# A change to a kernel

A Trainium2 kernel in raw Bass. Each change is traced through the code before it is run; then its result is given, and at the end why.

## The inputs

From the reference program:

~~~python
D_MODEL = 1024
BATCH = 1
SEQ = 256
DEPTH = 2
EPS = 1e-6
HG_HEADS = 4
HG_HEAD_DIM = 128
HG_DIM = HG_HEADS * HG_HEAD_DIM
GLA_HEADS = 4
GLA_DK = 64
GLA_DV = 128
GLA_KDIM = GLA_HEADS * GLA_DK
GLA_VDIM = GLA_HEADS * GLA_DV
GLA_RANK = 16
GLA_TAU = 16.0
LA_CHUNK = 64
NSA_HEADS = 8
NSA_KV_GROUPS = 2
NSA_REP = NSA_HEADS // NSA_KV_GROUPS
NSA_DH = 64
NSA_DIM = NSA_HEADS * NSA_DH
NSA_KV_DIM = NSA_KV_GROUPS * NSA_DH
CMP_STRIDE = 16
CMP_BLK = 2 * CMP_STRIDE
CMP_HID = 128
SLC_BLK = 64
N_SEL = 16
WIN = 512
Q_BLOCK = 128
ROPE_THETA = 500000.0
ROT_DIM = NSA_DH // 4
N_BRANCH = 3
FF_DIM = ((8 * D_MODEL // 3 + 255) // 256) * 256
IN_SPLITS = (HG_DIM, HG_DIM, HG_DIM, HG_DIM,
             GLA_KDIM, GLA_KDIM, GLA_VDIM, GLA_RANK, GLA_VDIM,
             NSA_DIM, NSA_KV_DIM, NSA_KV_DIM, NSA_KV_DIM, NSA_KV_DIM, NSA_KV_DIM, NSA_KV_DIM,
             3 * NSA_HEADS,
             N_BRANCH * D_MODEL)
IN_COLS = sum(IN_SPLITS)
CHUNK = 64
N_ODD = DEPTH // 2
def setup_inputs(seed=0):
    out = dict(first_inputs(seed))
    for name, value in second_inputs(seed + 1).items():
        if name != "x":
            out[name + "_2"] = value
    return out
def setup_inputs(seed=0):
    import zlib
    import numpy as np
    out = dict(_drawn_inputs(seed))
    spreads = {}
    factors = {'hg_lb': 2.908,
     'hg_norm_g': 4.204,
     'gla_norm_g': 3.474,
     'cmp_pos_k': 22.271,
     'pool_scale_2': 3.583,
     'rel_bias_2': 4.864,
     'ssm_conv_b_2': 5.849,
     'ssm_D_2': 3.702,
     'ssm_norm_w_2': 3.419,
     'moe_b_group_2': 17.644,
     'moe_b_expert_2': 22.626,
     'cmp_pos_v': 2.886,
     'norm2_g': 3.132}
    for name, (base, spread) in spreads.items():
        noise = np.random.default_rng([zlib.crc32(name.encode()), seed]).standard_normal(out[name].shape)
        drawn = base * np.exp(spread * noise) if base else spread * noise
        out[name] = __import__('jax').numpy.asarray(drawn.astype(out[name].dtype))
    for name, factor in factors.items():
        out[name] = (out[name] * factor).astype(out[name].dtype)
    return out
~~~

## The kernel

This version passes the check below. Parts that the changes do not touch are left out, as marked.

~~~python
import math
from contextlib import ExitStack, contextmanager
import numpy as np
import concourse.bass as bass
from concourse import mybir
ALU = mybir.AluOpType
ACT = mybir.ActivationFunctionType
F32 = mybir.dt.float32
U32 = mybir.dt.uint32
AX_X = mybir.AxisListType.X
P = 128
T = 256
TT = T // P
D = 1024
KD = D // P
DEPTH = 2
EPS = 1e-6
# ... lines 18 to 39 left out
ATT_H, ATT_DH = 8, 64
# ... lines 41 to 107 left out
def rows(v):
# ... lines 109 to 158 left out
def constants():
# ... lines 160 to 163 left out
    ones = np.ones((P, P), np.float32)
# ... lines 165 to 167 left out
    for base in (0, NSA_DH):
# ... lines 169 to 176 left out
    for base in (0, NSA_DH):
# ... lines 178 to 198 left out
class Count:
    def __init__(self, sem):
        self.sem, self.n, self.base = sem, 0, 0
# ... lines 202 to 204 left out
class InOrder:
    def __init__(self, eng, count):
        self.eng, self.count = eng, count
    def __call__(self, ins):
        ins.then_inc(self.count.sem, self.count.one())
        self.eng.wait_ge(self.count.sem, self.count.n)
class Ring:
    def __init__(self, dram, raw, high, low, raw_full, unit_done, high_done, split):
        self.dram, self.raw, self.high, self.low, self.raw_full = dram, raw, high, low, raw_full
        self.unit_done, self.high_done, self.split = unit_done, high_done, split
        self.place, self.loads, self.limit = 0, [0] * RING, N_UNITS
# ... lines 216 to 224 left out
class Units:
    def __init__(self, ring, n):
        self.ring, self.first, self.n = ring, ring.place, n
        self.done0, self.split0, self.high0 = ring.unit_done.n, ring.split.n, ring.high_done.n
        self.turn = []
        for i in range(n):
            s = (self.first + i) % RING
            ring.loads[s] += 1
            self.turn.append(ring.loads[s])
        self.more = [self.first + i + RING < ring.limit for i in range(n)]
        self.load_more = [self.first + i + 2 * RING < ring.limit for i in range(n)]
        ring.place += n
        ring.unit_done.n += n
        ring.split.n += n
        ring.high_done.n += n
    def done(self, i):
        return self.ring.unit_done.sem, self.done0 + i + 1
# ... lines 242 to 247 left out
    def scalar(self, act, i):
        if self.more[i]:
            s = (self.first + i) % RING
            act.wait_ge(*self.done(i))
            act.wait_ge(self.ring.raw_full[s], 16 * self.turn[i])
            self.ring.round_high(act, s).then_inc(self.ring.high_done.sem, 1)
# ... lines 254 to 267 left out
class Product:
    def __init__(self, units, block0, tiles, kt, banks, token_major=False):
        self.units, self.block0, self.kt, self.banks, self.token_major = units, block0, kt, banks, token_major
        self.pairs = []
        for j in range((tiles + 1) // 2):
            last = block0 + min(2 * (j + 1), tiles) * kt - 1
            if last % BLOCKS == BLOCKS - 1:
                done = units.done(last // BLOCKS)
            else:
                banks.done.n += 1
                done = (banks.done.sem, banks.done.n)
            b = banks.take()
            self.pairs.append((b, banks.reads[b] - 1, done, min(2, tiles - 2 * j)))
# ... lines 281 to 293 left out
    def tensor(self, pe, x, j, only=None, ready=None):
        b, before, done, tiles = self.pairs[j]
# ... lines 296 to 330 left out
class Banks:
    def __init__(self, ps, read, done, first, n):
        self.ps, self.read, self.done, self.first, self.n = ps, read, done, first, n
        self.reads, self.turn = [0] * n, 0
# ... lines 335 to 339 left out
def hybrid_and_moe(nc, stream, const_in, par1_in, lb_in, par2_in, par3_in, ada_in, c_in, bias_in, x_in, out):
    with ExitStack() as everywhere:
# ... lines 342 to 345 left out
        def signal(name):
            counts.append(Count(sem(name)))
            return counts[-1]
        def sb(name, shape, scope=everywhere, dt=F32):
            if dt == F32R and name not in ("high", "low"):
                ahead = (PLACE - nc.sbuf_base) % STEP
                if ahead:
                    scope.enter_context(nc.sbuf_tensor("ahead_of_" + name, [P, ahead // 4], F32))
            tile = scope.enter_context(nc.sbuf_tensor(name, shape, dt))
            short = -((4 * math.prod(shape[1:]) + 31) // 32 * 32) % LINE
            if short:
                scope.enter_context(nc.sbuf_tensor("after_" + name, [P, short // 4], F32))
            return tile
        ps = everywhere.enter_context(nc.psum_tensor("ps", [P, 8, BANK], F32))
# ... lines 360 to 364 left out
        xT = sb("xT", [P, KD, T])
        hh = sb("hh", [P, KD, T], dt=F32R)
        hl = sb("hl", [P, KD, T], dt=F32R)
        h = (hh, hl)
        mod = sb("mod", [P, 2, 48])
        mgain = sb("mgain", [P, 5, KD])
# ... lines 371 to 376 stand in the diff
        par1 = sb("par1", [P, DEPTH, N_PAR1], hybrid)
        first_halves = sb("first_rstd", [P, 4, TT], hybrid)
        def C(name, lo=0, n=None):
            at, w = CONST[name]
            tile, at = (const, at) if at < N_KEPT else (const1, at - N_KEPT)
            return tile[:, at + lo:at + lo + (w - lo if n is None else n)]
# ... lines 383 to 385 left out
        def P2(name):
            at, w = PAR2[name]
            return par2[:, at:at + w]
        def P3(name):
            at, w = PAR3[name]
            return par3[:, at:at + w]
# ... lines 392 to 396 left out
        ident, ones = C("ident"), C("ones")
        ring = Ring(stream, raw, high, low, [sem(f"raw_full{i}") for i in range(RING)], signal("unit_done"),
                    signal("high_done"), signal("unit_split"))
        banks = Banks(ps, [sem(f"bank_read{i}") for i in range(4)], signal("bank_done"), 0, 4)
# ... lines 401 to 405 left out
        dve_step, act_step, pool_step = signal("dve_step"), signal("act_step"), signal("pool_step")
        squares, summed, variance, deviation = (signal(n) for n in ("squares", "summed", "variance", "deviation"))
# ... lines 408 to 417 left out
        def tell(ins, count):
            return ins.then_inc(count.sem, count.one())
        def first_loads(sp):
            for c in range(KD // 2):
                sp.dma_start(xT[:, 2 * c:2 * c + 2, :], x_in[:, 2 * c:2 * c + 2, :]).then_inc(x_loaded[c], 16)
# ... lines 423 to 446 left out
        def square_tiles(act, c):
# ... lines 448 to 455 stand in the diff
            return (hf, hq)[k // 4][:, k % 4, :]
        def square_gained(act, c):
            for k in (2 * c, 2 * c + 1):
                ins = act.activation(gained(k), xT[:, k, :], ACT.Square, scale=P3("final_1")[:, k:k + 1])
# ... lines 460 to 477 stand in the diff
                out = self.out
                for c in range(KD // 2):
                    act.wait_ge(norm_scaled.sem, norm_scaled.base + c + 1)
                    for m in (2 * c, 2 * c + 1):
                        ins = act.activation(out[:, m, :], out[:, m, :], ACT.Identity, bias=self.shift[:, m:m + 1])
                    done(ins)
# ... lines 484 to 530 stand in the diff
        def flat(a):
            return a.rearrange("p a b -> p (a b)")
        class Residual:
            def __init__(self, n_units, kt, x, gate=None):
                self.w, self.n, self.x, self.gate = ring.claim(n_units), n_units, x, gate
                self.prod = Product(self.w, 0, KD, kt, banks)
                self.ready = None
# ... lines 538 to 544 left out
            def scalar(self, act, j):
                for i in self.prod.units_of(j):
                    self.w.scalar(act, i)
                self.prod.after_read(act, j)
# ... lines 549 to 558 left out
        def residual_product(res):
            with new_stage() as block:
# ... lines 561 to 576 left out
                def _(dve):
                    for j in range(KD // 2):
                        units = list(res.prod.units_of(j))
                        for i in units[:-1]:
# ... lines 581 to 588 stand in the diff
                self.gain, self.turn = gain, turn
                self.uh, self.ul, self.staged = buffers
                self.row = stat[:, 2, :]
            def at(self, count, of, n):
                return count.sem, count.base + self.turn * of + n
            def halves(self, n):
                return (self.uh, self.ul) if n < KD // 2 else h
            def weigh(self, dve, n):
                c = n % (KD // 2)
                if n >= 2:
                    dve.wait_ge(*self.at(split_x, KD, n - 1))
# ... lines 600 to 606 left out
            def round(self, act, n):
                c = n % (KD // 2)
                act.wait_ge(*self.at(weighed, KD, n + 1))
                tell(act.copy(self.halves(n)[0][:, 2 * c:2 * c + 2, :], self.staged[:, n % 2, :, :]), rounded_x)
            def split(self, dve, n):
                c = n % (KD // 2)
                xh, xl = self.halves(n)
                dve.wait_ge(*self.at(rounded_x, KD, n + 1))
                tell(dve.tensor_tensor(xl[:, 2 * c:2 * c + 2, :], self.staged[:, n % 2, :, :],
                                       xh[:, 2 * c:2 * c + 2, :].bitcast(F32), ALU.subtract), split_x)
            def early(self, pe, c):
                pe.wait_ge(*self.at(split_x, KD, c + 1))
            def late(self, pe, c):
                pe.wait_ge(*self.at(split_x, KD, KD // 2 + c + 1))
# ... lines 621 to 628 left out
            def spread(self, pe):
                pe.wait_ge(*self.at(rstd_column, 1, 1))
                for t in range(TT):
                    ins = pe.matmul(ps[:, 6, t * P:(t + 1) * P], first_halves[:, 2, t:t + 1].broadcast_to([P, P]), ident,
                                    start=True, stop=True)
                tell(ins, rstd_row)
            def deviation(self, act):
                act.wait_ge(*self.at(variance, 1, 1))
                tell(act.activation(first_halves[:, 1, :], first_halves[:, 0, :], ACT.Sqrt), deviation)
            def column(self, dve):
                dve.wait_ge(*self.at(summed, 1, 1))
                tell(dve.tensor_scalar(first_halves[:, 0, :].unsqueeze(2), ps[:, 4:4 + TT, 0:1], 1.0 / D, EPS, ALU.mult, ALU.add), variance)
                dve.wait_ge(*self.at(deviation, 1, 1))
                tell(dve.reciprocal(first_halves[:, 2, :], first_halves[:, 1, :]), rstd_column)
            def take_row(self, dve):
                dve.wait_ge(*self.at(rstd_row, 1, 1))
# ... lines 645 to 669 left out
            def scalar(self, act, res, product):
                if res is None:
                    first_parameters(act)
                    self.round(act, 0)
                    first_round(act, 0)
                    for j in range(1, KD // 2):
                        self.round(act, j)
                    first_round(act, 1)
                    for j in range(KD // 2):
                        square_tiles(act, j)
                    for j in range(2, RING):
                        first_round(act, j)
                for j in range(KD // 2 if res is not None else 0):
                    res.scalar(act, j)
                    self.round(act, j)
                    square_tiles(act, j)
                self.deviation(act)
                c = KD // 2
                self.round(act, c)
                product(act, 0)
                self.round(act, c + 1)
                product(act, 1)
                if res is None:
                    bounds_exponentials(act)
                    late_parameters(act)
                self.round(act, c + 2)
                self.round(act, c + 3)
                product(act, 2)
                product(act, 3)
# ... lines 699 to 747 left out
        both = [flat(a[:, 12:20, :])[:, 0:16 * 2 * (2 * NCMP + 2)].rearrange("p (j c) -> p j c", j=16) for a in (fh, fl)]
# ... lines 749 to 777 left out
        class Projections:
            def __init__(self):
                self.w = ring.claim(sum(n for _, n in UNITS1[:14]))
                self.pairs, at = [], 0
                for name, n in UNITS1[:14]:
                    prod = Product(self.w, at * BLOCKS, n, KD, banks, name in ("hi", "gv", "nvsw"))
                    self.pairs += [(name, prod, j) for j in range((n + 1) // 2)]
                    at += n
                self.mine = range(0)
# ... lines 787 to 810 left out
            def scalar(self, act, p):
                name, prod, j = self.pairs[p]
                units = self.units(p)
                for i in units[:-1]:
                    self.w.scalar(act, i)
                if name in ("hq", "hog", "gog"):
                    dst = {"hq": hq, "hog": hog, "gog": gog}[name]
                    acc = prod.wait(act, j)
                    act.activation(dst[:, 2 * j:2 * j + 2, :], acc.rearrange("p (m t) -> p m t", m=2), ACT.Silu) \
                        .then_inc(prod.read(j), 1)
                self.w.scalar(act, units[-1])
# ... lines 822 to 879 left out
        def log_sigmoid_tail(act, buf, wait_for, tell_to):
            done = InOrder(act, act_step)
            if wait_for is not None:
# ... lines 883 to 886 left out
        def prepare_hgrn(layer, proj, n):
# ... lines 888 to 891 left out
            with new_stage() as block:
# ... lines 893 to 895 left out
                def normed(pe, c):
                    pe.wait_ge(split_x.sem, split_x.base - KD // 2 + c + 1)
# ... lines 898 to 979 left out
        def linear_attention(q, k, v, g, tiles, dk, gate, gain, branch, proj, plan, n_tail):
# ... lines 981 to 1007 left out
            with new_stage() as block:
# ... lines 1009 to 1012 left out
                def _(dve):
# ... lines 1014 to 1089 left out
                    dve.wait_ge(deviation.sem, deviation.base + 1)
# ... lines 1091 to 1105 left out
                def _(act):
# ... lines 1107 to 1128 left out
                    act.wait_ge(variance.sem, variance.base + 1)
# ... lines 1130 to 1194 left out
        def attention(block, items, q_of, k_of, add_of, weight_of, small, prob, turned, values, act_after,
                      dve_after, beside=None, before=None):
            parts = ((0, P), (P, 3 * P))
            @block.tensor
            def _(pe):
# ... lines 1200 to 1205 left out
                def turn(i):
# ... lines 1207 to 1209 left out
                    for c in range(3):
                        ins = pe.transpose(ps[:, 6 + i % 2, c * P:(c + 1) * P], prob[i % 2][:, c * P:(c + 1) * P], ident)
                    tell(ins, pt_done)
                if before is not None:
                    before(pe)
# ... lines 1215 to 1222 stand in the diff
                    if beside is not None:
                        beside.tensor_item(pe, i)
                    values(pe, i)
            @block.vector
            def _(dve):
                done = InOrder(dve, dve_step)
# ... lines 1229 to 1259 left out
            def _(act):
                def exponentials(i):
                    s = small[:, i % 2, :]
                    act.wait_ge(to_act.sem, to_act.base + i + 1)
                    for t, (lo, hi) in enumerate(parts):
                        ins = act.activation(prob[i % 2][:, lo:hi], prob[i % 2][:, lo:hi], ACT.Exp,
                                             bias=s[:, 2 + t:3 + t], accum_out=s[:, 4 + t:5 + t])
# ... lines 1267 to 1277 left out
        class Mix:
            def __init__(self):
                self.gate, self.branch, self.units = {}, {}, []
                self.mine = range(0)
# ... lines 1282 to 1309 left out
            def scalar(self, act, p):
                n, c = divmod(MIX_ORDER[p], 3)
                w, i = self.units[p]
                if c == 1:
                    acc = self.gate[n].wait(act, 0)
                    if 2 <= n < AHEAD:
                        self.branch[n - 2].after_read(act, 0)
                    act.activation(self.sig(n), acc, ACT.Tanh, scale=0.5).then_inc(self.gate[n].read(0), 1)
                w.scalar(act, i)
            def vector(self, dve, p):
                n, c = divmod(MIX_ORDER[p], 3)
                w, i = self.units[p]
                if c == 2:
# ... lines 1323 to 1328 left out
                    else:
                        part = flat(hq[:, j % 2 * 2:j % 2 * 2 + 2, :])
                        dve.scalar_tensor_tensor(part, self.sig(n), 1.0, acc, ALU.add, ALU.mult).then_inc(self.branch[n].read(0), 1)
# ... lines 1332 to 1347 stand in the diff
        def rope(mix, turns):
# ... lines 1349 to 1381 left out
        def compress(w, mix, turns):
# ... lines 1383 to 1387 left out
            with new_stage() as block:
# ... lines 1389 to 1454 left out
                def _(act):
# ... lines 1456 to 1464 left out
                    for i in range(2):
                        w.scalar(act, 2 * i)
                        act.wait_ge(to_act.sem, to_act.base + i + 3)
                        tell(act.activation(hid[:, i, :], W[:, 2, 64 * i:64 * i + 2 * NCMP], ACT.Gelu_apprx_tanh,
                                            bias=cstat[:, 0, i:i + 1]), to_pe2)
# ... lines 1470 to 1588 left out
        class Modulation:
            def __init__(self, turn, lo, n, scope):
                self.turn, self.lo, self.n = turn, lo, n
                self.rows = sb(f"ada_rows_{turn}", [P, 2, D], scope)
                self.c = sb(f"c_act_{turn}", [P, D], scope)
                self.dealt = self.loads = 0
            def sync(self, sp, upto):
                if self.loads == 0:
                    sp.dma_start(self.c[:, :], c_in).then_inc(c_loaded, 16)
                for i in range(self.loads, min(upto + 2, self.n)):
# ... lines 1599 to 1601 left out
                    sp.dma_start(self.rows[:, i % 2, :], ada_in[self.lo + i, :, :]).then_inc(ada_full[i % 2], 16)
            def scalar(self, act):
                act.wait_ge(c_loaded, 16 * (self.turn + 1))
                tell(act.activation(self.c[:, :], self.c[:, :], ACT.Silu), c_ready)
# ... lines 1606 to 1633 left out
        def feed_forward(mix, turns, out, w, prod, mods, down, entry, entry2, proj):
# ... lines 1635 to 1640 left out
            def rows(i, u):
# ... lines 1642 to 1753 left out
                        dve.tensor_tensor(mgain[:, 4, :], mgain[:, 0, :], P3("final_1"), ALU.mult)
# ... lines 1755 to 1827 left out
        def shift(l, i):
# ... lines 1829 to 1832 left out
        pooled, pool_done, pool_scaled, pool_high, cat_split = (
            signal(n) for n in ("pooled", "pool_product_done", "pool_scaled", "pool_rounded", "both_branches_split"))
        class Pooling:
            def __init__(self, u, mean, cath, catl):
# ... lines 1837 to 1846 stand in the diff
                        ins = pe.matmul(ps[:, 2 + d // 2, d % 2 * T:(d % 2 + 1) * T], P2("pool_w")[:, d * P:(d + 1) * P],
                                        self.mean[:, 1, d, :], start=True, stop=True)
                    tell(ins, pool_done)
# ... lines 1850 to 1888 left out
        def pool_and_chunk_attention(norm):
# ... lines 1890 to 1897 left out
            bias = sb("bias", [P, ATT_H, 3 * P], pa)
# ... lines 1899 to 1901 left out
            with new_stage() as block:
                @block.sync
                def _(sp):
# ... lines 1905 to 1910 stand in the diff
                @block.vector
                def _(dve):
                    norm.vector(dve)
                    for i, (prod, dst) in enumerate(zip(prods, (q, k, v))):
                        for j in range(2):
                            units = list(prod.units_of(j))
                            w.vector(dve, units[0])
                            norm.normed_x(dve, 2 * i + j)
                            acc = prod.wait(dve, j).rearrange("p (m t) -> p m t", m=2)
                            to = dst[:, :, j * T:(j + 1) * T] if dst is v else dst[:, 2 * j:2 * j + 2, :]
# ... lines 1921 to 1930 left out
                def _(act):
                    act.dma_start(flat(bias[:, :, :]), bias_in).then_inc(bias_loaded, 16)
# ... lines 1933 to 1989 left out
        hidden_done, silu_done, product_step, weighed, hidden_high = (
# ... lines 1991 to 2050 left out
        def mixture(l, norm, last=False):
# ... lines 2052 to 2064 left out
            def rows(i):
                return min(max((i - 11) * ADA // 80, 0), ADA)
            with new_stage() as block:
                @block.sync
                def _(sp):
# ... lines 2070 to 2073 left out
                    if last:
                        for c in range(KD // 2):
                            sp.wait_ge(out_scaled.sem, out_scaled.base + c + 1)
                            sp.dma_start(out[:, 2 * c:2 * c + 2, :], xT[:, 2 * c:2 * c + 2, :]).then_inc(stored, 16)
                        sp.wait_ge(stored, 16 * KD // 2)
                @block.tensor
                def _(pe):
# ... lines 2081 to 2092 left out
                    def down(j):
# ... lines 2094 to 2096 left out
                        for m in range(KD):
                            ins = three_products(pe, ps[:, 4 + m // 2, m % 2 * T:(m % 2 + 1) * T],
                                                 [a[:, m * P:(m + 1) * P] for a in halves], x,
                                                 j == 0 and m % 2 == 0, j == E_N - 1, skip_group_check=True)
                        ins.then_inc(ring.unit_done.sem, 1)
                    def spread(p):
                        if p >= 2:
                            pe.wait_ge(weighed.sem, weighed.base + p - 1)
                        for i in range(2):
                            o = ps[:, 2 + p % 2, i * T:(i + 1) * T]
                            one = eye[:, 2 * p + i:2 * p + i + 1].broadcast_to([2 * E_N, P])
                            ins = pe.matmul(o, one, comb[:, :], start=True, stop=True)
                        tell(ins, spread_done)
                    def logits_of():
                        for t in range(TT):
                            for k in range(KD):
# ... lines 2113 to 2118 stand in the diff
                        if s == 0:
                            logits_of()
                        if s == LAG - 2:
                            pe.wait_ge(combine_ready.sem, combine_ready.base + 1)
                            for t in range(TT):
                                ins = pe.transpose(ps[0:2 * E_N, 3, t * P:(t + 1) * P], combine[:, t, :], ident)
# ... lines 2125 to 2137 left out
                    else:
                        pe.wait_ge(hidden_done.sem, hidden_done.base + E_N // 2)
                        for c in range(KD // 2):
                            for j in by_tile:
                                halves = w.arrived(pe, down_at(j))
                                x = (hidh[:, j // 2 % PAIRS, j % 2, :], hidl[:, j // 2 % PAIRS, j % 2, :])
                                for m in (2 * c, 2 * c + 1):
                                    ins = three_products(pe, ps[:, 4 + c, m % 2 * T:(m % 2 + 1) * T],
                                                         [a[:, m * P:(m + 1) * P] for a in halves], x,
                                                         False, j == E_N - 1, skip_group_check=True)
                                if c == KD // 2 - 1:
                                    ins.then_inc(ring.unit_done.sem, 1)
                            if c < KD // 2 - 1:
                                tell(ins, tiles_done)
# ... lines 2152 to 2157 stand in the diff
                        p = s // 2
                        act.wait_ge(*w.done(up_at(s) + 1))
# ... lines 2160 to 2162 left out
                    def round_hidden(p):
                        act.wait_ge(weighed.sem, weighed.base + p + 1)
                        if p >= PAIRS:
                            act.wait_ge(*w.done(down_at(2 * (p - PAIRS) + 1)))
                        tell(act.copy(hidh[:, p % PAIRS, :, :], hid[:, p % PAIRS, :, :]), hidden_high)
                    norm.scalar(act)
                    for i in range(2):
                        act.copy(eye[i * E_N:(i + 1) * E_N, :], ident[i * E_N:(i + 1) * E_N, i * E_N:(i + 1) * E_N])
                    w.scalar(act, up_at(0))
                    gexp, esel = rtmp[:, :, 1:1 + E_G], rtmp[:, :, 3 + 3 * E_G:3 + 3 * E_G + E_PER]
                    act.wait_ge(to_act.sem, to_act.base + 1)
                    tell(act.activation(gexp, gexp, ACT.Exp), to_dve)
                    for s in range(E_N + LAG):
# ... lines 2176 to 2188 left out
                        if s == LAG - 2:
                            act.wait_ge(to_act2.sem, to_act2.base + 1)
                            tell(act.copy(comb[:, :], comb_t[:, :]), to_dve2)
# ... lines 2192 to 2196 left out
                        act.wait_ge(mixed_in.sem, mixed_in.base + c + 1)
                        square_tiles(act, c)
# ... lines 2199 to 2205 stand in the diff
                        dve.wait_ge(silu_done.sem, silu_done.base + s + 1)
                        h_ = hid[:, s // 2 % PAIRS, s % 2, :]
                        tell(dve.tensor_tensor(h_, h_, ps[:, s % 2, T:2 * T], ALU.mult), product_step)
                    def weigh(p):
# ... lines 2210 to 2212 left out
                        tell(dve.tensor_tensor(h_, h_, ps[:, 2 + p % 2, :].rearrange("p (i t) -> p i t", i=2), ALU.mult),
                             weighed)
# ... lines 2215 to 2260 left out
                    for m in range(KD):
                        if last and m == KD - 2:
                            dve.wait_ge(*w.done(3 * E_N - 1))
                        elif last and m % 2 == 0:
                            dve.wait_ge(tiles_done.sem, tiles_done.base + m // 2 + 1)
                        ins = dve.scalar_tensor_tensor(xT[:, m, :], ps[:, 4 + m // 2, m % 2 * T:(m % 2 + 1) * T],
                                                       gate_of[:, m:m + 1], xT[:, m, :], ALU.mult, ALU.add)
# ... lines 2268 to 2280 stand in the diff
            moe.close()
        mixed_in = signal("mixture_added")
        tiles_done, final_summed, out_scaled = (signal(n) for n in ("last_tiles_done", "final_squares_summed", "output_scaled"))
        z_banks = Banks(ps, [sem(f"z_bank_read{i}") for i in range(2)], banks.done, 0, 2)
        steps_ready, sums_done, sums_read, x_ready, x_turned, x_scaled, decays_ready = (
            signal(n) for n in ("time_steps_ready", "running_sums_done", "running_sums_read", "convolved",
                                "x_turned", "x_scaled", "decays_ready"))
        cb_done, cb_read, bc_done, exp_done, m_ready, y_done, y_read, gate_ready, gated_, rstd_done, spread_done, scaled, z_rounded, z_split = (
            signal(n) for n in ("cb_done", "cb_read", "decay_sums_done", "decay_ready", "weights_ready", "y_done",
                                "y_read", "z_tanh", "z_gated", "z_rstd", "z_spread", "z_scaled", "z_rounded", "z_split"))
        def mamba(norm):
# ... lines 2292 to 2317 left out
            conv_w = P2("conv_w").rearrange("p (i c) -> p i c", i=SSM_CONV)
            rounds = [(c4, t) for c4 in range(KS // 4) for t in range(TT)]
            heads = BANK // SSM_P
            with new_stage() as block:
                @block.sync
                def _(sp):
                    w.sync(sp)
                @block.tensor
                def _(pe):
                    def steps_product():
                        for t in range(TT):
                            for k in range(KD):
                                ins = pe.matmul(ps[:, 4, t * SSM_H:(t + 1) * SSM_H], hT[:, k, t * P:(t + 1) * P],
                                                P2("w_dt")[:, k * SSM_H:(k + 1) * SSM_H], start=(k == 0), stop=(k == KD - 1))
                        tell(ins, pe_to_dve)
                    def running_sums():
                        pe.wait_ge(steps_ready.sem, steps_ready.base + 1)
                        pe.matmul(ps[:, 5, 0:SSM_H], C("upper", 0, P), a[:, 0, :], start=True, stop=True)
                        pe.matmul(ps[:, 5, SSM_H:2 * SSM_H], ones, a[:, 0, :], start=True, stop=False)
# ... lines 2337 to 2341 left out
                    def turn(c4):
# ... lines 2343 to 2345 left out
                        for n in (2 * c4, 2 * c4 + 1):
                            if n >= 4:
                                pe.wait_ge(x_scaled.sem, x_scaled.base + n - 3)
                            for m in range(4):
# ... lines 2350 to 2355 stand in the diff
                            steps_product()
# ... lines 2357 to 2425 left out
                            scale_x(j - 3)
                @block.scalar
                def _(act):
                    norm.scalar(act)
                    for i in range(2):
                        act.copy(eye[i * SSM_H:(i + 1) * SSM_H, :], ident[i * SSM_H:(i + 1) * SSM_H, i * SSM_H:(i + 1) * SSM_H])
                    act.copy(ident_r[:, :], ident)
                    w.scalar(act, 0)
                    log_sigmoid_tail(act, soft[:, :], (to_act.sem, to_act.base + 1), to_dve2)
                    tell(act.activation(rate[:, :], P2("a_log"), ACT.Exp), to_dve2)
                    for j in range(KX // 2):
# ... lines 2437 to 2449 left out
                        for m in range(2):
                            c = 2 * j + m
                            ins = act.activation(xbc[:, c, :], cv[:, j % 2, m, :], ACT.Silu,
                                                 bias=P2("conv_b")[:, c:c + 1])
# ... lines 2454 to 2462 left out
            with new_stage() as block:
# ... lines 2464 to 2467 left out
                def _(pe):
# ... lines 2469 to 2500 left out
                    def spread(b):
                        pe.wait_ge(rstd_done.sem, rstd_done.base + b + 1)
                        for g in range(2):
                            for t in range(TT):
                                ins = pe.matmul(ps[:, 5, g * T + t * P:g * T + (t + 1) * P],
                                                rstd[:, b % 2, 1, t, g:g + 1].broadcast_to([P, P]), ident,
                                                start=True, stop=True)
                        tell(ins, spread_done)
# ... lines 2509 to 2534 left out
                def _(dve):
# ... lines 2536 to 2563 left out
                    def reciprocals(b):
                        dve.wait_ge(deviation.sem, deviation.base + b + 1)
                        tell(dve.reciprocal(rstd[:, b % 2, 1, :, :], rstd[:, b % 2, 0, :, :]), rstd_done)
# ... lines 2567 to 2575 left out
                    def rest_of_z(g):
                        dve.wait_ge(z_rounded.sem, z_rounded.base + g + 1)
                        dve.tensor_tensor(zl[:, 2 * g:2 * g + 2, :], z(g), zh[:, 2 * g:2 * g + 2, :].bitcast(F32),
                                          ALU.subtract).then_inc(z_split.sem, z_split.one())
# ... lines 2580 to 2614 left out
                def _(act):
                    def exponentials(hd):
# ... lines 2617 to 2621 left out
                        tell(act.activation(seg[:, hd % 4, T:T + P], o[:, T:T + P], ACT.Exp,
                                            bias=nacs[:, 1, hd:hd + 1]), exp_done)
# ... lines 2624 to 2633 left out
                    def deviations(b):
                        act.wait_ge(variance.sem, variance.base + b + 1)
                        tell(act.activation(rstd[:, b % 2, 0, :, :], rstd[:, b % 2, 0, :, :], ACT.Sqrt), deviation)
# ... lines 2637 to 2732 left out
~~~

## The check

Each version is built for the chip and then run in the instruction-level simulator with its race detector on. The run must end, and the outputs must be finite and agree with the reference within bounds. A version can fail by a data race, a semaphore race, a deadlock, NaN or inf, wrong values, a read of memory that it has not written, or a refusal by the build. The simulator fills memory that was never written with NaN and refuses most reads of bytes that still belong to an earlier tile.

## Change 1, to the kernel above

~~~diff
--- before.py
+++ after.py
@@ -371,6 +371,7 @@
         sq = sb("sq", [P, KD, T])
         stat = sb("stat", [P, 4, T])
         small = sb("small", [P, 2, 8])
+        columns_of = sb("norm_columns", [P, 4, 2, TT])
         lb = sb("lb", [P, DEPTH * HG_H])
         hybrid = ExitStack()
         const1 = sb("hybrid_const", [P, N_CONST - N_KEPT], hybrid)
@@ -448,8 +449,12 @@
             tell(act.activation(sq[:, 2 * c:2 * c + 2, :], xT[:, 2 * c:2 * c + 2, :], ACT.Square), squares)
         def add_squares(pe, c, turn=0, bank=4):
             pe.wait_ge(squares.sem, squares.base + turn * KD // 2 + c + 1)
+            return column_sums(pe, c, bank, lambda k: sq[:, k, :])
+        def column_sums(pe, c, bank, of):
             for k in (2 * c, 2 * c + 1):
-                ins = pe.matmul(ps[:, bank, 0:T], ones, sq[:, k, :], start=(k == 0), stop=(k == KD - 1))
+                for t in range(TT):
+                    ins = pe.matmul(ps[:, bank, t:t + 1], of(k)[:, t * P:(t + 1) * P], ones[:, 0:1],
+                                    start=(k == t == 0), stop=(k == KD - 1), skip_group_check=True)
             return ins
         gained_squares = signal("gained_squares")
         def gained(k):
@@ -460,18 +465,30 @@
             tell(ins, gained_squares)
         def add_gained(pe, c):
             pe.wait_ge(gained_squares.sem, gained_squares.base + c + 1)
-            for k in (2 * c, 2 * c + 1):
-                ins = pe.matmul(ps[:, 5, 0:T], ones, gained(k), start=(k == 0), stop=(k == KD - 1))
-            return ins
+            return column_sums(pe, c, 5, gained)
+        rstd_column, rstd_row = (signal(n) for n in ("rstd_column", "rstd_row"))
         norm_scaled, norm_rounded, norm_split = (signal(n) for n in ("norm_scaled", "norm_rounded", "norm_split"))
+        def deviations(act, rows):
+            act.wait_ge(variance.sem, variance.base + 1)
+            tell(act.activation(columns_of[:, 1, 0:rows, :], columns_of[:, 0, 0:rows, :], ACT.Sqrt), deviation)
+        def reciprocals(dve, rows):
+            dve.wait_ge(deviation.sem, deviation.base + 1)
+            tell(dve.reciprocal(columns_of[:, 2, 0:rows, :], columns_of[:, 1, 0:rows, :]), rstd_column)
         class Norm:
             def __init__(self, gain, shift, out):
                 self.gain, self.shift, self.out = gain, shift, out
+                self.rows = 1
+            def spread(self, pe):
+                pe.wait_ge(rstd_column.sem, rstd_column.base + 1)
+                for i in range(self.rows):
+                    for t in range(TT):
+                        ins = pe.matmul(ps[:, 6, i * T + t * P:i * T + (t + 1) * P],
+                                        columns_of[:, 2, i, t:t + 1].broadcast_to([P, P]), ident, start=True, stop=True)
+                    tell(ins, rstd_row)
             def ready(self, pe, c):
                 pe.wait_ge(norm_split.sem, norm_split.base + c + 1)
             def scalar(self, act):
-                act.wait_ge(variance.sem, variance.base + 1)
-                tell(act.activation(stat[:, 1, :], stat[:, 0, :], ACT.Sqrt), deviation)
+                deviations(act, self.rows)
                 self.scalar_tiles(act)
             def scalar_tiles(self, act):
                 done = InOrder(act, act_step)
@@ -484,47 +501,45 @@
                     tell(act.copy(hh[:, 2 * c:2 * c + 2, :], out[:, 2 * c:2 * c + 2, :]), norm_rounded)
             def vector(self, dve):
                 dve.wait_ge(summed.sem, summed.base)
-                tell(dve.tensor_scalar(stat[:, 0, :], ps[:, 4, 0:T], 1.0 / D, EPS, ALU.mult, ALU.add), variance)
+                tell(dve.tensor_scalar(columns_of[:, 0, 0, :], ps[:, 4, 0:TT], 1.0 / D, EPS, ALU.mult, ALU.add), variance)
                 self.vector_tiles(dve)
             def vector_tiles(self, dve):
                 done = InOrder(dve, dve_step)
                 out = self.out
                 def scale(c):
                     for k in (2 * c, 2 * c + 1):
-                        ins = dve.scalar_tensor_tensor(out[:, k, :], xT[:, k, :], self.gain[:, k:k + 1], stat[:, 2, :],
+                        ins = dve.scalar_tensor_tensor(out[:, k, :], xT[:, k, :], self.gain[:, k:k + 1], ps[:, 6, 0:T],
                                                        ALU.mult, ALU.mult)
                     tell(ins, norm_scaled)
                 def split(c):
                     dve.wait_ge(norm_rounded.sem, norm_rounded.base + c + 1)
                     tell(dve.tensor_tensor(hl[:, 2 * c:2 * c + 2, :], out[:, 2 * c:2 * c + 2, :],
                                            hh[:, 2 * c:2 * c + 2, :].bitcast(F32), ALU.subtract), norm_split)
-                dve.wait_ge(deviation.sem, deviation.base + 1)
-                done(dve.reciprocal(stat[:, 2, :], stat[:, 1, :]))
+                reciprocals(dve, self.rows)
+                dve.wait_ge(rstd_row.sem, rstd_row.base + 1)
                 for c in range(KD // 2):
                     scale(c)
                     if c:
                         split(c - 1)
                 split(KD // 2 - 1)
         class FirstNorm(Norm):
-            def scalar(self, act):
-                act.wait_ge(variance.sem, variance.base + 1)
-                tell(act.activation(stat[:, 1, :], stat[:, 2, :], ACT.Sqrt), deviation)
-                tell(act.activation(stat[:, 3, :], stat[:, 0, :], ACT.Sqrt), deviation)
-                self.scalar_tiles(act)
+            def __init__(self, gain, shift, out):
+                Norm.__init__(self, gain, shift, out)
+                self.rows = 2
             def vector(self, dve):
                 done = InOrder(dve, dve_step)
                 dve.wait_ge(summed.sem, summed.base)
-                dve.tensor_scalar(stat[:, 0, :], ps[:, 4, 0:T], 1.0 / D, EPS, ALU.mult, ALU.add)
-                done(dve.tensor_scalar(stat[:, 3, :], ps[:, 5, 0:T], 1.0 / D, None, ALU.mult))
-                tell(dve.scalar_tensor_tensor(stat[:, 2, :], stat[:, 0, :], EPS, stat[:, 3, :], ALU.mult, ALU.add), variance)
+                dve.tensor_scalar(columns_of[:, 0, 1, :], ps[:, 4, 0:TT], 1.0 / D, EPS, ALU.mult, ALU.add)
+                done(dve.tensor_scalar(columns_of[:, 3, 0, :], ps[:, 5, 0:TT], 1.0 / D, None, ALU.mult))
+                tell(dve.scalar_tensor_tensor(columns_of[:, 0, 0, :], columns_of[:, 0, 1, :], EPS, columns_of[:, 3, 0, :],
+                                              ALU.mult, ALU.add), variance)
                 self.vector_tiles(dve)
             def normed_x(self, dve, i):
-                if i == 0:
-                    dve.wait_ge(deviation.sem, deviation.base + 2)
-                    InOrder(dve, dve_step)(dve.reciprocal(stat[:, 1, :], stat[:, 3, :]))
-                elif i <= KD // 2:
+                if i == 1:
+                    dve.wait_ge(rstd_row.sem, rstd_row.base + 2)
+                if 1 <= i <= KD // 2:
                     for k in (2 * i - 2, 2 * i - 1):
-                        dve.scalar_tensor_tensor(xT[:, k, :], xT[:, k, :], P3("final_1")[:, k:k + 1], stat[:, 1, :],
+                        dve.scalar_tensor_tensor(xT[:, k, :], xT[:, k, :], P3("final_1")[:, k:k + 1], ps[:, 6, T:2 * T],
                                                  ALU.mult, ALU.mult)
         ADA = 6 * KD
         IN_SWIGLU = 24
@@ -581,8 +596,7 @@
                             res.unit(dve, i)
                         res.add(dve, j)
                         res.unit(dve, units[-1])
-        weighed, rounded_x, split_x, rstd_column, rstd_row = (
-            signal(n) for n in ("x_weighed", "x_rounded", "x_split", "rstd_column", "rstd_row"))
+        weighed, rounded_x, split_x = (signal(n) for n in ("x_weighed", "x_rounded", "x_split"))
         EARLY = 4
         class Entry:
             def __init__(self, gain, buffers, turn=0):
@@ -1215,8 +1229,6 @@
                 score(0)
                 score(1)
                 for i in range(items):
-                    if beside is not None:
-                        beside.tensor_ahead(pe, i)
                     turn(i)
                     if i + 2 < items:
                         score(i + 2)
@@ -1332,16 +1344,14 @@
                         self.branch[n].after_read(dve, 0)
                         tell(dve.tensor_tensor(m, m, part, ALU.add), mixed)
                 w.vector(dve, i)
-            def tensor_ahead(self, pe, i):
-                for p in self.mine[i:i + 1]:
+            def tensor_item(self, pe, i):
+                for p in self.mine[max(i - 1, 0):max(i, 0)]:
                     self.tensor(pe, p)
-            def tensor_item(self, pe, i):
-                pass
             def scalar_item(self, act, i):
-                for p in self.mine[max(i - 2, 0):max(i - 1, 0)]:
+                for p in self.mine[max(i - 3, 0):max(i - 2, 0)]:
                     self.scalar(act, p)
             def vector_item(self, dve, i):
-                for p in self.mine[max(i - 2, 0):max(i - 1, 0)]:
+                for p in self.mine[max(i - 3, 0):max(i - 2, 0)]:
                     self.vector(dve, p)
         mixed, mix_rounded, mix_split = signal("mixed"), signal("mix_rounded"), signal("mix_split")
         keys_ready, third_split = signal("compressed_keys_ready"), signal("third_branch_split")
@@ -1837,10 +1847,9 @@
                 self.u, self.mean, self.cath, self.catl = u, mean, cath, catl
                 self.w = ring.claim(4)
                 self.prod = Product(self.w, 0, 4, KD, mix_banks)
-            def tensor_ahead(self, pe, i):
+            def tensor_item(self, pe, i):
                 if i < 4:
                     self.prod.tensor(pe, h, i // 2, only=i % 2)
-            def tensor_item(self, pe, i):
                 if i == ATT_H - 1:
                     pe.wait_ge(pooled.sem, pooled.base + 4)
                     for d in range(4):
@@ -1905,6 +1914,7 @@
                     w.sync(sp)
                 @block.tensor
                 def _(pe):
+                    norm.spread(pe)
                     for i, prod in enumerate(prods):
                         for j in range(2):
                             prod.tensor(pe, h, j, None, norm.ready if i == j == 0 else None)
@@ -2113,6 +2123,7 @@
                                 ins = pe.matmul(ps[:, 2, t * RT:(t + 1) * RT], hT[:, k, t * P:(t + 1) * P],
                                                 P2(f"router_{l}")[:, k * RT:(k + 1) * RT], start=(k == 0), stop=(k == KD - 1))
                         tell(ins, logits_done)
+                    norm.spread(pe)
                     for s in range(E_N + LAG):
                         if s < E_N:
                             up(s)
@@ -2152,6 +2163,11 @@
                             if c:
                                 add_squares(pe, c - 1, bank=2)
                         tell(add_squares(pe, KD // 2 - 1, bank=2), final_summed)
+                        pe.wait_ge(rstd_column.sem, rstd_column.base + 2)
+                        for t in range(TT):
+                            ins = pe.matmul(ps[:, 6, t * P:(t + 1) * P], columns_of[:, 2, 1, t:t + 1].broadcast_to([P, P]),
+                                            ident, start=True, stop=True)
+                        tell(ins, rstd_row)
                 @block.scalar
                 def _(act):
                     def silu(s):
@@ -2199,7 +2215,7 @@
                     if last:
                         act.activation(stat[:, 3, 0:1], ones[:, 0:1], ACT.Sqrt)
                         act.wait_ge(variance.sem, variance.base + 2)
-                        tell(act.activation(stat[:, 1, :], stat[:, 0, :], ACT.Sqrt), deviation)
+                        tell(act.activation(columns_of[:, 1, 1, :], columns_of[:, 0, 1, :], ACT.Sqrt), deviation)
                 @block.vector
                 def _(dve):
                     def product(s):
@@ -2268,13 +2284,14 @@
                         if m % 2:
                             tell(ins, mixed_in)
                     if last:
-                        done = InOrder(dve, dve_step)
                         dve.wait_ge(final_summed.sem, final_summed.base + 1)
-                        tell(dve.tensor_scalar(stat[:, 0, :], ps[:, 2, 0:T], 1.0 / D, EPS, ALU.mult, ALU.add), variance)
+                        tell(dve.tensor_scalar(columns_of[:, 0, 1, :], ps[:, 2, 0:TT], 1.0 / D, EPS, ALU.mult, ALU.add),
+                             variance)
                         dve.wait_ge(deviation.sem, deviation.base + 2)
-                        done(dve.reciprocal(stat[:, 2, :], stat[:, 1, :]))
+                        tell(dve.reciprocal(columns_of[:, 2, 1, :], columns_of[:, 1, 1, :]), rstd_column)
+                        dve.wait_ge(rstd_row.sem, rstd_row.base + 2)
                         for k in range(KD):
-                            ins = dve.scalar_tensor_tensor(xT[:, k, :], xT[:, k, :], P2("final")[:, k:k + 1], stat[:, 2, :],
+                            ins = dve.scalar_tensor_tensor(xT[:, k, :], xT[:, k, :], P2("final")[:, k:k + 1], ps[:, 6, 0:T],
                                                            ALU.mult, ALU.mult)
                             if k % 2:
                                 tell(ins, out_scaled)
@@ -2350,6 +2367,7 @@
                                 ins = pe.transpose(ps[:, 4 + n % 4, m * P:(m + 1) * P],
                                                    xbc[:, 4 * c4 + m, n % 2 * P:(n % 2 + 1) * P], ident)
                             tell(ins, x_turned)
+                    norm.spread(pe)
                     for j in range(KX // 2):
                         prod.tensor(pe, h, j, None, norm.ready if j == 0 else None)
                         if j == 0:
~~~

### Trace

Step 1. The diff, hunk by hunk.
- Tile `columns_of`, [P, 4, 2, TT] F32: 64 bytes of data per partition.
- `add_squares`/`column_sums`: sums now land as one column per token tile in bank 4 (or 2), with columns 0 and 1 written.
- `add_gained` does the same in bank 5. `rstd_column` and `rstd_row` are declared earlier. New `deviations` and `reciprocals` write `columns_of`, and `Norm.spread` writes bank 6; `rows` is 1.
- `Norm.vector`/`vector_tiles` read `ps[:, 6, 0:T]` in place of `stat[:, 2, :]`.
- `FirstNorm` has `rows = 2`; `normed_x` reads `ps[:, 6, T:2 * T]`.
- The old declaration of the two signals is dropped.
- Attention: the `tensor_ahead` call is removed. Mix hooks move from p=i to p=i-1 (tensor) and from p=i-2 to p=i-3 (scalar, vector). Pooling does its product in `tensor_item`.
- `norm.spread(pe)` is added in the pool stage, the mixture and mamba.
- The last mixture gains its own spread into bank 6, and its deviation, reciprocal and scaling move to `columns_of` and bank 6.

Step 2. Column sums: are the values and written bits right? The call has `of(k)[:, t * P:(t + 1) * P]` stationary, K=128 features and M=128 tokens, with `ones[:, 0:1]` moving, N=1. Output column t holds the token's sum. `start=(k == t == 0)` is true only at k=0, t=0. That clears the bank's bits and writes column 0. At k=0, t=1 the bit of column 1 is clear, so it overwrites. A middle trip, k=3, adds to both columns; k=7 stops. The first-in-bank idiom in the Trainium skill's PSUM page covers disjoint columns exactly so. The sums are right.

Step 3. Operands for `columns_of`. `Norm.vector` writes `[:, 0, 0, :]`, [P, 2], from `ps[:, 4, 0:TT]`, [P, 2]. Sqrt reads `[:, 0, 0:rows, :]`. For FirstNorm, row 1 (mean square plus EPS) is written by the first tensor_scalar and row 0 by scalar_tensor_tensor after `done`, so both rows exist before `variance`. `[:, 3, 0, :]` is written before it is read. The reciprocal fills `[:, 2, 0:rows, :]` before `rstd_column`. One increment each of `deviation` and `rstd_column` covers both rows, and the printed `deviation.base + 2` wait left `normed_x`. Nothing is read unwritten.

Step 4. Is the scaling operand legal? `dve.scalar_tensor_tensor(out, xT, gain, ps[:, 6, 0:T], ...)` has one PSUM tensor input, one SBUF tensor and a pointer scalar. The skill permits one PSUM input on VectorE. Its output is in SBUF. This is legal.

Step 5. The spread with rows=1, in the mixture and mamba. PE waits `rstd_column.base + 1`, issues t=0 into columns 0:128 and t=1 into 128:256 of bank 6, and the last matmul carries `rstd_row`. DVE waits for base+1. MATMULs complete in program order, so both are landed and PE has no further bank 6 write until the products permit one. The first product is behind `norm.ready`, which goes up to `norm_split.base + 4`. split(3) follows `norm_rounded`, which follows `norm_scaled` for c=3, so all eight bank 6 reads are complete. Later users (`ps[:, 4 + m // 2, ...]` at m=4,5 in the mixture, `4 + n % 4` at n=2 in mamba) come after that. This case holds.

Step 6. The spread with rows=2, in the pool stage. The lines are:
`for i in range(self.rows): for t in range(TT): ins = pe.matmul(ps[:, 6, i * T + t * P:...], ...)`, then `tell(ins, rstd_row)` inside the loop over i.
Issue on PE: i=0 writes columns 0:128 and 128:256, and `rstd_row` becomes base+1. i=1 writes columns 256:384 and 384:512, and `rstd_row` becomes base+2. T=256 floats is 1 KiB, so both halves fill the same 2 KiB bank 6, on all four quadrants.
DVE, in the inherited `vector_tiles`, has `dve.wait_ge(rstd_row.sem, rstd_row.base + 1)` and then scale(0), reading `ps[:, 6, 0:T]`. Does anything keep PE from writing bank 6 during this read? PE's only wait in `spread` is on `rstd_column.base + 1`, already met; between the i=0 matmul and the i=1 matmuls PE waits for nothing. DVE does not wait for base+2 until `normed_x` with i=1, after `norm.vector(dve)` has returned. So scale(0), k=0, starts at base+1 while PE writes columns 256:512 of the same bank and quadrants.
The Trainium skill's PSUM page says that a TensorE write and a VectorE read in one bank and quadrant at once collide, even at disjoint columns. Disjoint halves are therefore no defence. The two accesses have no ordering path in either direction.

Step 7. Could timing hide it? After the i=0 increment, PE has two F32 matmuls of 128 columns already behind it in the queue, with nothing between. DVE's wait is released by that very increment and its next instruction reads the bank. An unordered pair is a fault on any schedule; overlap here is also very near in time. Is the data itself damaged in a plain model? The second row's `start=True` clears bits, not data, so columns 0:256 stay intact. The fault is the bank access, not the values.

Step 8. `normed_x`. It waits base+2 at i=1, so both rows of the spread are complete, and i=1..4 reads columns 256:512 while products run in the banks of `banks` (0 to 3). Bank 6 next belongs to attention's `ps[:, 6 + i % 2, ...]` transpose, behind weights that DVE prepares later. The exact wait in `turn` is left out.

Step 9. The final spread in the last mixture. It waits `rstd_column.base + 2`, which DVE gives only after `final_summed`. That follows squares of all four tile pairs, which follow `mixed_in`, and therefore the residual reads of bank 6 at m=4,5. DVE then waits `rstd_row.base + 2`; the norm's spread gave one and this one the second, after both t. The sums in bank 2 use the same idiom as step 2. `columns_of[:, 1, 1, :]` and `[:, 2, 1, :]` are written before being read. This is ordered.

Step 10. Attention hooks. With `mine[max(i - 1, 0):max(i, 0)]`, i=0 gives nothing, i=1 gives p=0, and i=5 gives p=4. Scalar and vector give p=0 at i=3 instead of i=2. The lag between tensor and the readers is still two. Whether every p is reached depends on the length of `mine` and on the bounds of the act and dve loops, which are left out. Pooling now issues its part after `turn(i)` and `score(i + 2)`, for i=0..3 with d products only at i=7. Its printed lines keep their order within PE. No printed line shows a cycle.

Step 11. Weighing. The column arithmetic, the single-row spreads and the final spread are ordered. The pool stage is not: `rstd_row` at base+1 releases DVE onto bank 6 while PE fills its other half. That is met in the first stage of the second block, before the final norm could matter. The unseen bounds of step 10 are a lesser doubt. The forecast is a PSUM bank conflict reported as a data race.

Verdict before the run: it fails with a data race (chance of passing: 14 in 100).

### Result

The version failed with a data race.

~~~text
PsumBankConflict: PSUM bank conflict (core 0): DVE READ(ps) and the earlier PE WRITE(ps) both use PSUM bank 6, partitions 0-31, and nothing orders them: the earlier instruction is PE instruction #8454 and engine DVE is only synchronized with PE instructions through #8452.
Prior Instruction I-14324 :  PE Matmult out=[dt.float32@ps_set+3456:[[4096, 128], [1, 128]]] in=[dt.float32@const_set:[[716, 128], [1, 128]], dt.float32@norm_columns_set+11:[[16, 128], [0, 128]]] start_tensor_calc=True stop_tensor_calc=True tile_size=(128, 128) tile_position=(0, 0)  update:S[rstd_row]++1
Current Instruction I-14649 : DVE TensorScalarPtr wait:S[rstd_row]>=5 out=[dt.float32@sq_set:[[2048, 128], [1, 256]]] in=[dt.float32@xT_set:[[2048, 128], [1, 256]], dt.float32@mgain_set+32:[[40, 128], [1, 1]], dt.float32@ps_set+3072:[[4096, 128], [1, 256]]] op0=AluOpType.mult reverse0=False op1=AluOpType.mult reverse1=False apply_transpose=False is_tensor_scalar_addr=False is_scalar_tensor_tensor=True is_tensor_tensor_scan=False negate_second_output=False 
~~~

## Trying a fix

Step 6 found this: PE #8454 writes `ps+3456`, columns 384:512 of bank 6, from `norm_columns+11`, row 1, t=1. DVE reads `ps+3072` after `S[rstd_row]>=5`, synchronized only through #8452. `vector_tiles` must wait for every row; `normed_x` already waits for both.

~~~diff
--- before.py
+++ after.py
@@ -517,5 +517,5 @@
                                            hh[:, 2 * c:2 * c + 2, :].bitcast(F32), ALU.subtract), norm_split)
                 reciprocals(dve, self.rows)
-                dve.wait_ge(rstd_row.sem, rstd_row.base + 1)
+                dve.wait_ge(rstd_row.sem, rstd_row.base + self.rows)
                 for c in range(KD // 2):
                     scale(c)
~~~

`FirstNorm` now waits for base+2, the increment on the last bank 6 matmul of `spread`, so all four writes precede every scaling read. `spread` waits for nothing that DVE gives after `rstd_column`, so no cycle arises. One-row norms keep base+1, and the last mixture's count stays at 2. The remaining risk is a fault hidden so far, mainly the shifted `mine` slices, whose bounds are left out. Chance of passing: 80 in 100.

The patched version passed the check.

The run confirms that waiting for `rstd_row.base + self.rows` closes the conflict; the patched version was not run on a chip. It cures the fault with the order that one shared bank needs. It gives up the overlap of the first scaling with row 1's spread and leaves the wait at `i == 1` in `normed_x` redundant. One `tell` after both loops, with base + 1 in both waits, is another place to mend. No run tested the attention hooks alone.

## Why change 1 failed

The rule comes from the message and from the Trainium skill's PSUM page: two engines in one bank and quadrant at once collide, disjoint columns included. The page has such a pair raise an error and return wrong data, so a chip would be exposed whenever the two overlap. Before the change the scaling read `stat` in SBUF, which PE cannot write.

The trace in hindsight. Step 6 decided it, by following the first row's increment to the read that it releases. Steps 8 and 10 rest partly on left-out lines: the wait in `turn`, the length of `mine` and the other engines' loop bounds. The patched version keeps the column sums, the final spread and the shifted attention hooks of steps 2, 9 and 10 as the change wrote them, so its pass supports them together under this check, though none was tested alone.

To carry over. When one loop fills two halves of a PSUM bank and signals after each half, check whether the first signal lets another engine read or write the bank while the second half is still being written. Judge this by bank and quadrant, not by columns.
